# A change to a kernel

A Trainium2 kernel in Tile. Each change is traced through the code before it is run; then its result is given, and at the end why.

## The inputs

From the reference program:

~~~python
D_MODEL = 1024
BATCH = 1
SEQ = 512
DEPTH = 2
CHUNK = 64
N_A_LAYERS = DEPTH // 2
N_B_LAYERS = DEPTH - N_A_LAYERS
A_HEADS = 8
A_KEY_DIM = 128
A_VAL_DIM = D_MODEL // A_HEADS
A_FORGET_DIM = A_HEADS * A_KEY_DIM
A_IN_DIM = 2 * A_FORGET_DIM + 2 * D_MODEL
B_HEADS = 16
B_HEAD_DIM = D_MODEL // B_HEADS
B_DIM = B_HEADS * B_HEAD_DIM
B_PAST_CHUNKS = 8
B_BAND = (B_PAST_CHUNKS + 1) * CHUNK
REL_CLIP = 256
N_REL = REL_CLIP + CHUNK
FFN_DIM = -(-8 * D_MODEL // (3 * 256)) * 256
NORM_EPS = 1e-6
N_MOD = 6
MASK_VALUE = -1e30
MIN_FORGET = 1e-30
kernel_name = "yoco_hgrn2_chunk_band_attention_trunk"
_drawn_inputs = setup_inputs
def setup_inputs(seed: int = 0) -> dict:
    key = jax.random.key(seed)
    ks = jax.random.split(key, 24)
    f32 = jnp.float32
    nrm = lambda k, shape, s: jax.random.normal(k, shape, f32) * s
    D = D_MODEL
    return {
        "x": nrm(ks[0], (BATCH, SEQ, D), 1.0),
        "c": nrm(ks[1], (BATCH, D), 1.0),
        "mod_w": nrm(ks[2], (DEPTH, D, N_MOD * D), 0.5 * D ** -0.5),
        "mod_b": nrm(ks[3], (DEPTH, N_MOD * D), 0.02),
        "norm_mix": 1.0 + nrm(ks[4], (DEPTH, D), 0.02),
        "norm_ffn": 1.0 + nrm(ks[5], (DEPTH, D), 0.02),
        "ffn_w_in": nrm(ks[6], (DEPTH, D, 2 * FFN_DIM), D ** -0.5),
        "ffn_w_out": nrm(ks[7], (DEPTH, FFN_DIM, D), FFN_DIM ** -0.5),
        "a_w_in": nrm(ks[8], (N_A_LAYERS, D, A_IN_DIM), D ** -0.5),
        "a_w_out": nrm(ks[9], (N_A_LAYERS, D, D), D ** -0.5),
        "a_lb": nrm(ks[10], (N_A_LAYERS, A_FORGET_DIM), 1.0),
        "a_out_norm": 1.0 + nrm(ks[11], (N_A_LAYERS, A_VAL_DIM), 0.02),
        "kv_norm": 1.0 + nrm(ks[12], (D,), 0.02),
        "kv_mod_w": nrm(ks[13], (D, 2 * D), 0.5 * D ** -0.5),
        "kv_mod_b": nrm(ks[14], (2 * D,), 0.02),
        "kv_w": nrm(ks[15], (D, 2 * B_DIM), D ** -0.5),
        "b_w_q": nrm(ks[16], (N_B_LAYERS, D, B_DIM), D ** -0.5),
        "b_w_o": nrm(ks[17], (N_B_LAYERS, B_DIM, D), B_DIM ** -0.5),
        "b_rel_bias": nrm(ks[18], (N_B_LAYERS, N_REL, B_HEADS), 0.5),
        "final_norm": 1.0 + nrm(ks[19], (D,), 0.02),
    }
def setup_inputs(seed=0):
    import zlib
    import numpy as np
    out = dict(_drawn_inputs(seed))
    spreads = {}
    factors = {'norm_mix': 8.0,
     'norm_ffn': 6.835,
     'a_out_norm': 8.0,
     'kv_norm': 8.0,
     'kv_mod_b': 8.0,
     'b_rel_bias': 2.705,
     'final_norm': 2.838}
    for name, (base, spread) in spreads.items():
        noise = np.random.default_rng([zlib.crc32(name.encode()), seed]).standard_normal(out[name].shape)
        drawn = base * np.exp(spread * noise) if base else spread * noise
        out[name] = __import__('jax').numpy.asarray(drawn.astype(out[name].dtype))
    for name, factor in factors.items():
        out[name] = (out[name] * factor).astype(out[name].dtype)
    return out
~~~

## The kernel

This version passes the check below. Parts that the changes do not touch are left out, as marked.

~~~python
from contextlib import ExitStack
import numpy as np
import concourse.bass as bass
import concourse.tile as tile
from concourse import mybir
from concourse._compat import with_exitstack
F32 = mybir.dt.float32
F32R = mybir.dt.float32r
U8 = mybir.dt.uint8
AF = mybir.ActivationFunctionType
ALU = mybir.AluOpType
P = 128
D = 1024
S = 512
KT = D // P
NB = S // P
FF = 2816
FT = FF // P
AH = 8
BH = 16
BD = 64
NREL = 320
EPS = 1e-6
NEG = -1e30
MIN_FORGET = 1e-30
C_C = 0
C_MB = 8
C_KVB = C_MB + 96
C_NM = C_KVB + 16
C_NF = C_NM + 16
C_KVN = C_NF + 16
C_FIN = C_KVN + 8
C_LB = C_FIN + 8
C_ON = C_LB + 8
NCOL = C_ON + 1
FAST = (0, 1)
PLAIN = 4
# ... lines 38 to 44 stand in the diff
def trunk(ctx: ExitStack, tc: tile.TileContext, d, out):
    nc = tc.nc
    T, A, V, G = nc.tensor, nc.scalar, nc.vector, nc.gpsimd
    cst = ctx.enter_context(tc.tile_pool(name="cst", bufs=1))
    wp = ctx.enter_context(tc.tile_pool(name="wp", bufs=3))
    sm = ctx.enter_context(tc.tile_pool(name="sm", bufs=3))
    pp = ctx.enter_context(tc.tile_pool(name="pp", bufs=8, space=bass.MemoryType.PSUM))
    def bank(name):
        return pp.tile([P, S], F32, tag="ps", name=name)
    cols = cst.tile([P, NCOL], F32, tag="cols", name="cols")
    nc.sync.dma_start(cols, d["cols"])
# ... lines 56 to 63 stand in the diff
    V.memset(mean_col, 1.0 / D)
    eps = cst.tile([P, 1], F32, tag="eps", name="eps")
    V.memset(eps, EPS)
    nhalf = cst.tile([P, 8], F32, tag="nhalf", name="nhalf")
    V.memset(nhalf, -0.5)
    lb = cst.tile([P, AH], F32, tag="lb", name="lb")
    oml = cst.tile([P, AH], F32, tag="oml", name="oml")
    lbt = sm.tile([P, AH], F32, tag="lbt", name="lbt")
    V.tensor_sub(lbt, cols[:, C_LB:C_LB + AH], cols[:, C_LB:C_LB + AH])
    lbe = sm.tile([P, AH], F32, tag="lbe", name="lbe")
    A.activation(lbe, lbt, AF.Exp)
    lbr = sm.tile([P, AH], F32, tag="lbr", name="lbr")
    V.reciprocal(lbr, lbe)
    lbs = sm.tile([P, AH], F32, tag="lbs", name="lbs")
    V.tensor_mul(lbs, lbe, lbr)
    V.tensor_sub(lb, lbs, lbs)
    V.tensor_scalar(oml, lb, -1.0, 1.0, op0=ALU.mult, op1=ALU.add)
    cact = cst.tile([P, KT], F32, tag="cact", name="cact")
    csig = sm.tile([P, KT], F32, tag="csig", name="csig")
    A.activation(csig, cols[:, C_C:C_C + KT], AF.Sigmoid)
    V.tensor_mul(cact, cols[:, C_C:C_C + KT], csig)
    def by_transfer(key):
        return key[0] in [f"f{layer}" for layer in FAST] and key[1] == PLAIN - 1
    def split(raw, nk, n, nm, tag, key):
        wh = wp.tile([P, nk, n], F32R, tag=tag + "h", name=f"{nm}_h")
        wl = wp.tile([P, nk, n], F32R, tag=tag + "l", name=f"{nm}_l")
        A.activation(wh, raw, AF.Copy)
        if by_transfer(key):
            A.activation(wl, raw, AF.Copy, scale=-1.0)
            G.dma_start(out=wl, in_=raw, accum_op=ALU.add)
        else:
            low = V.tensor_sub(wl, raw, wh)
            if key[0] in ("av", "g", "zf", "q", "ao") or key[1] == "o":
                state["mods_after"] = low
        return wh, wl
# ... lines 99 to 101 left out
    state = {"loaded": 0, "split": 0, "used": 0}
    raws = {}
    LOAD_AHEAD, SPLIT_AHEAD = 2, 1
    def load(n):
        while state["loaded"] < min(n, len(plan)):
            key, src, nk, n_ = plan[state["loaded"]]
            nm = "_".join(str(x) for x in key)
            raws[key] = wp.tile([P, nk, n_], F32, tag="raw", name=f"r_{nm}")
            nc.sync.dma_start(raws[key], src)
            state["loaded"] += 1
    def fetch(i, ahead):
        load(i + LOAD_AHEAD + 1)
        if i + ahead + 1 < len(plan) and by_transfer(plan[i + ahead + 1][0]):
            ahead += 1
        while state["split"] < min(i + ahead + 1, len(plan)) and plan[state["split"]][0][-1] not in ("c1", "c2"):
            key, _, nk, n = plan[state["split"]]
            nm = "_".join(str(x) for x in key)
            raw = raws.pop(key)
            ready[key] = split(raw, nk, n, nm, "w", key)
            if key in shifts:
                sh = shifts[key]
                pa = sm.tile([P, S], F32, tag="et", name=f"wsh_{nm}", bufs=2)[:, 0:P]
                V.tensor_scalar_mul(pa, raw[:, 0, :], sh[:, 0:1])
                for kt in range(1, nk):
                    V.scalar_tensor_tensor(pa, raw[:, kt, :], sh[:, kt:kt + 1], pa, op0=ALU.mult, op1=ALU.add)
                partial[key] = pa
            state["split"] += 1
    def weight(key, ahead=SPLIT_AHEAD):
        assert plan[state["used"]][0] == key, (plan[state["used"]][0], key)
        fetch(state["used"], ahead)
        state["used"] += 1
        return ready.pop(key)
    def take(key):
        assert plan[state["used"]][0] == key, (plan[state["used"]][0], key)
        load(state["used"] + LOAD_AHEAD + 1)
        state["used"] += 1
        state["split"] = state["used"]
        return raws.pop(key)
    def mm3(ps, w, kt, u, start, stop):
        wh, wl = w
        uh, ul = u
        T.matmul(ps, wh[:, kt, :], uh, start=start, stop=False)
        T.matmul(ps, wh[:, kt, :], ul, start=False, stop=False)
        T.matmul(ps, wl[:, kt, :], uh, start=False, stop=stop)
    def proj(key, u, res, kts=range(KT)):
        w = weight(key)
        ps = bank("_".join(str(x) for x in key))
        for kt in range(KT):
            mm3(ps, w, kt, u[kt], kt == 0, kt == KT - 1)
            if kt == KT - 1:
                res.append(ps)
            yield
    def proj_tok(key, u, res):
        pss = [bank("_".join(str(x) for x in key) + f"_{b}") for b in range(NB)]
        for kp in range(KT // 2):
            wh, wl = weight(key + (kp,))
            for k2 in range(2):
                kt = 2 * kp + k2
                uh, ul = u[kt]
                for b in range(NB):
                    c = slice(b * P, (b + 1) * P)
                    T.matmul(pss[b], uh[:, c], wh[:, k2, :], start=kt == 0, stop=False)
                    T.matmul(pss[b], uh[:, c], wl[:, k2, :], start=False, stop=False)
                    T.matmul(pss[b], ul[:, c], wh[:, k2, :], start=False, stop=kt == KT - 1)
# ... lines 166 to 168 left out
    def usplit(pool, tag, src, nm):
        uh = pool.tile([P, S], F32R, tag=tag + "h", name=nm + "h")
        ul = pool.tile([P, S], F32R, tag=tag + "l", name=nm + "l")
        A.activation(uh, src, AF.Copy)
        V.tensor_sub(ul, src, uh)
        return uh, ul
    def square_into(acc, j, nm, c=slice(0, S)):
        if j == 0:
            A.activation(acc[:, c], h[0][:, c], AF.Square)
            return
        sq = sm.tile([P, S], F32, tag="sq", name=f"{nm}_sq{j}_{c.start}", bufs=2)
        if j < KT - 1 or nm == "n0":
            A.activation(sq[:, c], h[j][:, c], AF.Square)
        else:
            V.tensor_mul(sq[:, c], h[j][:, c], h[j][:, c])
        V.tensor_add(acc[:, c], acc[:, c], sq[:, c])
    def mean_square(acc, nm, b0=0, b1=NB):
        pst = bank(f"{nm}_ss{b0}")
        for b in range(b0, b1):
            T.matmul(pst[:, b:b + 1], acc[:, b * P:(b + 1) * P], mean_col, start=True, stop=True)
        return pst
    def rstd(pst, nm, b0=0, b1=NB):
        n = b1 - b0
        ms = sm.tile([P, NB], F32, tag="ms", name=f"{nm}_ms{b0}")
        A.activation(ms[:, 0:n], pst[:, b0:b1], AF.Identity, bias=eps)
        rs = sm.tile([P, NB], F32, tag="rs", name=f"{nm}_rs{b0}")
        G.tensor_tensor(rs[:, 0:n], ms[:, 0:n], nhalf[:, 0:n], op=ALU.pow)
        return rs
    def bcast(rs, nm, b0=0, b1=NB):
        n = b1 - b0
        dg = sm.tile([P, NB, P], F32, tag="ut", name=f"{nm}_dg{b0}", bufs=2)
        rb = bank(f"{nm}_rb{b0}")
        for b in range(n):
            V.tensor_scalar_mul(dg[:, b, :], ident, rs[:, b:b + 1])
            T.matmul(rb[:, b * P:(b + 1) * P], ones, dg[:, b, :], start=True, stop=True)
        return rb[:, 0:n * P]
    def rstd_bcast(pst, nm, b0=0, b1=NB):
        return bcast(rstd(pst, nm, b0, b1), nm, b0, b1)
    def scaled(j, a, nm):
        uh = cst.tile([P, S], F32R, tag=f"uh{j}", name=f"{nm}h{j}", bufs=1)
        ul = cst.tile([P, S], F32R, tag=f"ul{j}", name=f"{nm}l{j}", bufs=1)
        state["scaled"] = A.activation(uh, h[j], AF.Identity, scale=a)
        V.scalar_tensor_tensor(ul, h[j], a, uh, op0=ALU.mult, op1=ALU.subtract)
        return uh, ul
    def early_pair(keys, us, acc, nm):
# ... lines 214 to 220 left out
        pst = mean_square(acc, nm)
        go(EARLY[0], EARLY[1])
        rb = rstd_bcast(pst, nm)
        go(EARLY[1], KT)
        pb = bank(nm + "_b")
# ... lines 226 to 229 left out
        rbs = sm.tile([P, S], F32, tag="sq", name=nm + "_rbs", bufs=2)
        A.activation(rbs, rb, AF.Copy)
        outs = []
        for i, ps in enumerate(pss):
# ... lines 234 to 237 left out
    def modulated(pool, tag, j, rb, a, sh, nm):
        t = sm.tile([P, S], F32, tag="ut", name=f"{nm}_t{j}", bufs=2)
        V.scalar_tensor_tensor(t, h[j], a, rb, op0=ALU.mult, op1=ALU.mult)
        uh = pool.tile([P, S], F32R, tag=f"{tag}h{j}", name=f"{nm}h{j}", bufs=1)
        ul = pool.tile([P, S], F32R, tag=f"{tag}l{j}", name=f"{nm}l{j}", bufs=1)
# ... lines 243 to 245 left out
    def mod_vectors(names, extra=None):
        steps = [(vectors.index(v), j) for v in names for j in range(KT)]
        ahead = 2 if extra else 1
        rows, raw = {}, None
# ... lines 250 to 258 left out
        for n, (i, j) in enumerate(steps):
            load_row(n + ahead)
            if j == 0:
                raw = sm.tile([P, KT], F32, tag="mcol", name=f"mcol{i}", bufs=2)
# ... lines 263 to 270 left out
        for _ in gen:
# ... lines 272 to 276 left out
    def residual(j, ps, g, c=slice(0, S)):
# ... lines 278 to 295 left out
            state["mods_after"] = V.scalar_tensor_tensor(los[j][e], t, sh[:, k:k + 1], his[j][:, q, :],
                                                         op0=ALU.add, op1=ALU.subtract)
# ... lines 298 to 317 left out
    def ffn(layer, z0, u, g2, side, finish):
        nm = f"f{layer}"
        fast = layer in FAST
        with tc.tile_pool(name=nm, bufs=1) as fp:
# ... lines 322 to 330 left out
            def activated(n):
                if not fast or n == FT - 1:
                    return sm.tile([P, S], F32, tag="sq", name=f"{nm}_at{n}", bufs=2)
# ... lines 334 to 341 left out
                sg = sm.tile([P, S], F32, tag="ut", name=f"{nm}_s{n}", bufs=2)
# ... lines 343 to 381 left out
            if fast:
                pss = [bank(f"{nm}_o{n}_0") for n in range(2)]
                for ci, (k0, nk) in enumerate(chunks):
                    ws = [weight((nm, "o", n, ci)) for n in range(2)]
                    for kt in range(nk):
# ... lines 387 to 389 left out
                        for w, ps in zip(ws, pss):
                            mm3(ps, w, kt, a[k], k == 0, k == FT - 1)
                    for _ in range(2):
# ... lines 393 to 396 left out
            for n in range(2 if fast else 0, KT):
                ws = []
                cuts = (slice(0, S),) if n < KT - 1 or not layer else (slice(0, CUT), slice(CUT, S))
                for c in cuts:
                    ps = bank(f"{nm}_o{n}_{c.start}")
                    for ci, (k0, nk) in enumerate(chunks):
                        if c.start == 0:
                            ws.append(weight((nm, "o", n, ci)))
                        for kt in range(nk):
# ... lines 406 to 408 left out
                            mm3(ps[:, c], ws[ci], kt, [x[:, c] for x in a[k]], k == 0, k == FT - 1)
                        for _ in range(1 + (fast and ci == 0)):
# ... lines 411 to 414 left out
    def fast_tiles(fp, nm, slot, activated, kept, side):
        H = S // 2
        ops = {}
        def halves(key, raw, n_):
            wh = wp.tile([P, n_, 4, P], F32R, tag="wh", name=f"{key}_h")
            wl = wp.tile([P, n_, 4, P], F32R, tag="wl", name=f"{key}_l")
            A.activation(wh, raw, AF.Copy)
            V.tensor_sub(wl, raw, wh)
            return [(wh[:, i], wl[:, i]) for i in range(n_)]
        def prepare(n):
            m = f"{nm}_{n}"
            c1 = take((nm, n, "c1")).rearrange("p (o j) c -> p o j c", o=2)
            c2 = take((nm, n, "c2")).rearrange("p (o j) c -> p o j c", o=2)
            x1 = fp.tile([P, 2, 4, P], F32, tag="x1", name=f"{m}_x1")
            x2 = fp.tile([P, 2, 4, P], F32, tag="x2", name=f"{m}_x2")
            b11, b21, b22, b12 = c1[:, 0], c1[:, 1], c2[:, 0], c2[:, 1]
            t2, t1, t3, t4 = x1[:, 0], x1[:, 1], x2[:, 0], x2[:, 1]
            ops[n, 1], ops[n, 2] = halves(f"{m}_w1", c1, 2)
            V.tensor_sub(t1, b12, b11)
            V.tensor_sub(t2, b22, t1)
            yield
            ops[n, 6], ops[n, 5] = halves(f"{m}_w2", x1, 2)
            V.tensor_sub(t3, b22, b12)
            V.tensor_sub(t4, b21, t2)
            yield
            ops[n, 7], ops[n, 4] = halves(f"{m}_w3", x2, 2)
            yield
            ops[n, 3], = halves(f"{m}_w4", c2[:, 0:1], 1)
            yield
        def stream():
            for n in range(PLAIN, FT):
                yield from prepare(n)
        def product(n, i, ps, s, start, stop):
            wh, wl = ops.pop((n, i))
            for j in range(4):
                uh, ul = slot(j, s)
                f = start and j == 0
                T.matmul(ps, wh[:, j, :], uh, start=f, stop=False, skip_group_check=True)
                T.matmul(ps, wh[:, j, :], ul, start=False, stop=False, skip_group_check=True)
                T.matmul(ps, wl[:, j, :], uh, start=False, stop=stop and j == 3, skip_group_check=True)
        chunks = stream()
        done = {"n": 0}
        def ahead(upto):
            while done["n"] < upto and next(chunks, chunks) is not chunks:
                done["n"] += 1
        AHEAD = 2
        for i, n in enumerate(range(PLAIN, FT)):
            at = activated(n)
            r1, r2, r3 = (bank(f"{nm}_r{q}_{n}")[:, 0:H] for q in (1, 2, 3))
            pu = sm.tile([P, 2, H], F32, tag="ut", name=f"{nm}_pu{n}", bufs=2)
            qu = sm.tile([P, 2, H], F32, tag="et", name=f"{nm}_qu{n}", bufs=2)
# ... lines 466 to 469 left out
            A.activation(p1, r1, AF.Copy)
            product(n, 5, r2, 4, True, True)
            A.activation(p5, r2, AF.Copy)
            ahead(4 * i + 2 + AHEAD)
            product(n, 6, r1, 5, False, True)
            A.activation(u2, r1, AF.Copy)
# ... lines 476 to 480 left out
            A.activation(u3, r1, AF.Copy)
            ahead(4 * i + 4 + AHEAD)
            product(n, 3, r2, 7, False, True)
            V.tensor_add(row2, u3, p5)
            V.tensor_add(row1, r2, u2)
            V.tensor_mul(row1, row1, p1)
            product(n, 4, r1, 2, False, True)
            A.activation(p5, r1, AF.Silu)
            last = V.tensor_mul(row2, row2, p5)
            kept(n, at)
            if i % 3:
                state["mods_after"] = last
                next(side, None)
        state["mods_after"] = last
        fetch(state["used"] - 1, 1)
    mods = ctx.enter_context(ExitStack())
    mp = mods.enter_context(tc.tile_pool(name="mods", bufs=2))
    crow = mp.tile([P, D], F32, tag="crow", name="crow", bufs=1)
    mix = ctx.enter_context(ExitStack())
    hp = mix.enter_context(tc.tile_pool(name="hgrn", bufs=1))
# ... lines 501 to 527 stand in the diff
        mw = mrow.pop((j, v))
# ... lines 529 to 573 stand in the diff
        qq, f = early.get(p) or (hp.tile([P, 2, 2, S], F32, tag="qq", name=f"qq{p}", bufs=2),
                                 hp.tile([P, 2, S], F32, tag="f", name=f"f{p}", bufs=2))
        ks = hp.tile([P, 2, S], F32, tag="ks", name=f"ks{p}", bufs=2)
        sqs = []
        for e in range(2):
            hd = 2 * p + e
            sq = hp.tile([P, S], F32, tag="sgq", name=f"sgq{hd}", bufs=2)
            sqs.append(sq)
            if hd < 3:
                zf, q = f[:, e, :], qq[:, 0, e, :]
                bz, nbz, bq = (fb[:, r, c:c + 1] for r, c in ((0, 2 * hd), (1, 2 * hd), (0, 2 * hd + 1)))
                A.activation(sq, q, AF.Sigmoid, bias=bq)
                A.activation(ks[:, e, :], zf, AF.Sigmoid, scale=-1.0, bias=nbz)
                A.activation(f[:, e, :], zf, AF.Sigmoid, bias=bz)
            else:
                zf, q = zs[hd]
                A.activation(sq, q, AF.Sigmoid)
                A.activation(f[:, e, :], zf, AF.Sigmoid)
                A.activation(ks[:, e, :], zf, AF.Sigmoid, scale=-1.0)
        for e in range(2):
            hd = 2 * p + e
            if hd < 3:
                V.scalar_tensor_tensor(qq[:, 0, e, :], qq[:, 0, e, :], fb[:, 0, 2 * hd + 1:2 * hd + 2], sqs[e],
                                       op0=ALU.add, op1=ALU.mult)
            else:
                V.tensor_mul(qq[:, 0, e, :], zs[hd][1], sqs[e])
            if p:
                A.activation(f[:, e, :], f[:, e, :], AF.Identity, scale=oml[:, hd:hd + 1], bias=lb[:, hd:hd + 1])
                A.activation(ks[:, e, :], ks[:, e, :], AF.Identity, scale=oml[:, hd:hd + 1])
            else:
                V.tensor_scalar(f[:, e, :], f[:, e, :], oml[:, hd:hd + 1], lb[:, hd:hd + 1],
                                op0=ALU.mult, op1=ALU.add)
                V.tensor_scalar_mul(ks[:, e, :], ks[:, e, :], oml[:, hd:hd + 1])
        V.tensor_scalar_max(f, f, MIN_FORGET)
        V.tensor_mul(qq[:, 1], qq[:, 0], f)
        return qq, ks, f
    def core(p, qq, ks, f):
        qp = qq[:, 1]
        af = hp.tile([P, 2 * NB, 32], F32, tag="af", name=f"af{p}", bufs=1)
        G.memset(af, 0.0)
        mflat = af.rearrange("p n c -> p (n c)")
        def totals(hh, t):
            n = S // hh
            t2 = t.rearrange("p (n c) -> p n c", c=2)
            tn = hp.tile([P, n], F32, tag=f"t{hh}", name=f"t{p}_{hh}", bufs=1)
            V.tensor_mul(tn, t2[:, :, 0], t2[:, :, 1])
            return tn
        def advance(hh, t):
# ... lines 622 to 624 left out
            kv = ks.rearrange("p e (n c) -> p (e n) c", c=2 * hh)[:, :, 0:hh]
            V.tensor_mul(qv, qv, t2[:, :, 0:1].to_broadcast([P, n, hh]))
            state["mods_after"] = V.tensor_mul(kv, kv, t2[:, :, 1:2].to_broadcast([P, n, hh]))
        t = f.rearrange("p e s -> p (e s)")
        ps = bank(f"fine{p}_0")
        pv = ps.rearrange("p (n l c) -> p n l c", l=2, c=32)
        for b in range(NB):
            for e in range(2):
                for j in range(4):
                    c = b * P + 32 * j
                    T.matmul(pv[32 * j:32 * j + 32, e * NB + b, :, :], ks[:, e, c:c + 32], qq[:, :, e, c:c + 32],
                             start=True, stop=True)
        advance(1, t)
        t = totals(1, t)
        for l in range(2):
            V.copy_predicated(af, masks[:, l, :].rearrange("p (n c) -> p n c", c=32), pv[:, :, l, :])
        yield
        for l, hh in ((2, 2), (3, 4), (4, 8), (5, 16)):
            ps = bank(f"fine{p}_{hh}")
            for b in range(NB):
                for e in range(2):
                    for j in range(4):
                        c = b * P + 32 * j
                        o = (e * NB + b) * 32
                        T.matmul(ps[32 * j:32 * j + 32, o:o + 32], ks[:, e, c:c + 32], qp[:, e, c:c + 32],
                                 start=True, stop=True)
            advance(hh, t)
            t = totals(hh, t)
            V.copy_predicated(mflat, masks[:, l, :], ps[:, 0:256])
# ... lines 654 to 682 stand in the diff
        for e in range(2):
            for m in range(2):
                o = (2 * e + m) * P
                T.matmul(ps[:, o:o + P], ks[:, e, 256 * m:256 * m + P], qp[:, e, 256 * m + P:256 * m + 256],
                         start=True, stop=True)
        advance(128, t)
        A.activation(a128.rearrange("p e m c -> p (e m c)"), ps, AF.Copy)
        yield
        a256 = hp.tile([P, 2, 2, 256], F32, tag="a256", name=f"a256_{p}", bufs=1)
        for e in range(2):
            ps = bank(f"l256_{p}_{e}")
            for b in range(2):
                T.matmul(ps[:, 256 * b:256 * b + 256], ks[:, e, P * b:P * b + P], qp[:, e, 256:512],
                         start=True, stop=True)
            A.activation(a256[:, e].rearrange("p b c -> p (b c)"), ps, AF.Copy)
        yield
        ss = hp.tile([P, 2 * NB], F32, tag="oss", name=f"oss{p}", bufs=2)
        pso = []
        for e in range(2):
            hd = 2 * p + e
            po = bank(f"o{hd}")
            pso.append(po)
            vs = [vt[0][:, b, hd * P:(hd + 1) * P] for b in range(NB)]
            for j in range(NB):
                parts = [(ad[:, e, j, :], vs[j])]
                if j % 2:
                    parts.append((a128[:, e, j // 2, :], vs[j - 1]))
                if j >= 2:
                    parts += [(a256[:, e, b, (j - 2) * P:(j - 1) * P], vs[b]) for b in range(2)]
                for i, (l, r) in enumerate(parts):
                    T.matmul(po[:, j * P:(j + 1) * P], l, r, start=i == 0, stop=i == len(parts) - 1)
            for j in range(NB):
                sq = hp.tile([P, P], F32, tag="osq", name=f"osq{hd}_{j}", bufs=2)
                A.activation(sq, po[:, j * P:(j + 1) * P], AF.Square,
                             accum_out=ss[:, e * NB + j:e * NB + j + 1])
        ms = hp.tile([P, 2 * NB], F32, tag="oms", name=f"oms{p}", bufs=2)
        V.tensor_scalar(ms, ss, 1.0 / P, EPS, op0=ALU.mult, op1=ALU.add)
        rs = hp.tile([P, 2 * NB], F32, tag="ors", name=f"ors{p}", bufs=2)
        G.tensor_tensor(rs, ms, nhalf, op=ALU.pow)
        yield
        oes = []
        for e in range(2):
            hd = 2 * p + e
            oe = sm.tile([P, NB, P], F32, tag="et", name=f"oe{hd}", bufs=2)
            V.tensor_mul(oe, pso[e].rearrange("p (j c) -> p j c", c=P),
                         rs[:, e * NB:(e + 1) * NB].rearrange("p (j c) -> p j c", c=1).to_broadcast([P, NB, P]))
            oes.append(oe)
        yield
        yield
        for e in range(2):
            hd = 2 * p + e
            tp = bank(f"ot{hd}")
            for j in range(NB):
                T.transpose(tp[:, j * P:(j + 1) * P], oes[e][:, j, :], ident)
            A.activation(on[hd], tp, AF.Copy)
        yield
    CORE_STEPS = 13
    def gated(hd, sg):
        V.scalar_tensor_tensor(on[hd], on[hd], cols[:, C_ON:C_ON + 1], sg, op0=ALU.mult, op1=ALU.mult)
    def ysplit(hd):
        if hd % 4 == 0:
            ybuf["q"] = hp.tile([P, 4, S], F32R, tag="qq", name=f"yq{hd}", bufs=2)
# ... lines 745 to 747 left out
        else:
            t = hp.tile([P, 2, S], F32R, tag="ks" if hd % 4 == 2 else "f", name=f"yt{hd}", bufs=2)
            yh, yl = t[:, 0, :], t[:, 1, :]
        A.activation(yh, on[hd], AF.Copy)
        V.tensor_sub(yl, on[hd], yh)
        y.append((yh, yl))
# ... lines 754 to 758 left out
    def value_half(x):
        pss = []
        yield from proj_tok(("av", x), u, pss)
        if not x:
            vt.append(hp.tile([P, NB, D], F32, tag="vt", name="vt"))
        for b in range(NB):
            A.activation(vt[0][:, b, x * S:(x + 1) * S], pss[b], AF.Copy)
    vt = []
    def output_gate(hd):
        res = []
        yield from proj(("g", hd), u, res)
        sg = hp.tile([P, S], F32, tag="sgq", name=f"sgg{hd}", bufs=2)
# ... lines 771 to 773 left out
        else:
            late.append((hd, sg))
        yield
    def filler():
        yield from value_half(0)
        zs = {}
        for p, hds in ((1, (3,)), (2, (4, 5)), (3, (6, 7))):
            if p == 2:
                yield from value_half(1)
            for hd in GATES[p]:
                yield from output_gate(hd)
            for hd in hds:
                zs[hd] = []
                yield from proj(("zf", hd), u, zs[hd])
                yield from proj(("q", hd), u, zs[hd])
            gate[p] = gates(p, zs)
            yield
        for hd in range(4):
            if hd in GATES[4]:
                yield from output_gate(hd)
            ysplit(hd)
        for hd in range(4, AH):
            yield from output_gate(hd)
    late = []
    side = mod_vectors(("g1", "sc2", "sh2", "g2"), hp)
# ... lines 799 to 808 stand in the diff
            if next(fill, fill) is fill:
                pos = 1 << 30
                return
            pos += 1
            if pos >= MODS_FROM and pos % 5 == 0:
# ... lines 814 to 909 stand in the diff
        start, end = pos, ends[p]
        for i, _ in enumerate(core(p, *gate[p])):
            push(start + -(-(end - start) * (i + 1) * 8 // (CORE_STEPS * 7)))
        push(end + 9)
    push(1 << 29)
    for hd in (4, 5):
        ysplit(hd)
    drain(side)
    part = []
    for n in range(2):
        w, ps = weight(("ao", n)), bank(f"ao_{n}")
        part.append((w, ps))
        for kt in range(KT - 2):
            mm3(ps, w, kt, y[kt], kt == 0, False)
    for hd, sg in late:
        gated(hd, sg)
        ysplit(hd)
    acc = sm.tile([P, S], F32, tag="nacc", name="acc1", bufs=1)
    a_f = gain_scale(C_NF, mod["sc2"], "a_f0")
    shifts[("f0", 0, 0)] = shifts[("f0", 0, 1)] = mod["sh2"]
    us = []
    for n in range(KT):
        if n < len(part):
            w, ps = part[n]
            for kt in (KT - 2, KT - 1):
                mm3(ps, w, kt, y[kt], False, kt == KT - 1)
# ... lines 936 to 940 left out
        square_into(acc, n, "n1")
        us.append(scaled(n, a_f[:, n:n + 1], "us1"))
    z0, rb = early_pair((("f0", 0, 0), ("f0", 0, 1)), us, acc, "n1")
    mix.close()
    if 0 in FAST:
        u = rb, a_f, mod["sh2"]
    else:
        u = [modulated(up, "u", j, rb, a_f[:, j:j + 1], mod["sh2"][:, j:j + 1], "u1") for j in range(KT)]
        state["mods_after"] = state["modulated"]
    acc = sm.tile([P, S], F32, tag="nacc", name="acc2", bufs=1)
    us = []
    a_kv = cst.tile([P, KT], F32, tag="a_kv", name="a_kv")
    def finish(n, c):
        if n == 0:
            V.scalar_tensor_tensor(a_kv, mod["sck"], 1.0, cols[:, C_KVN:C_KVN + KT], op0=ALU.add, op1=ALU.mult)
        square_into(acc, n, "n2")
        us.append(scaled(n, a_kv[:, n:n + 1], "us2"))
    shifts[("k", 0)] = shifts[("k", 1)] = mod["shk"]
    with tc.tile_pool(name="mx", bufs=1) as mx:
        ffn(0, z0, u, mod["g2"], mod_vectors(("sck", "shk", "sc1b", "sh1b", "g1b"), mx), finish)
    a_q = gain_scale(C_NM + KT, mod["sc1b"], "a_q")
    z0, rb = early_pair((("k", 0), ("k", 1)), us, acc, "n2")
    ukv = [modulated(up, "u", j, rb, a_kv[:, j:j + 1], mod["shk"][:, j:j + 1], "ukv") for j in range(KT)]
    with tc.tile_pool(name="attn", bufs=1) as ap:
        uq = [modulated(ap, "uq", j, rb, a_q[:, j:j + 1], mod["sh1b"][:, j:j + 1], "uq") for j in range(KT)]
        vtb = ap.tile([P, NB, D], F32, tag="vtb", name="vtb")
# ... lines 967 to 973 left out
        zero = sm.tile([P, S], F32, tag="sq", name="zero", bufs=2)
        G.memset(zero, 0.0)
        klow = [[ap.tile([P, S], F32R, tag=f"kl{i}{e}", name=f"kl{i}{e}") for e in range(2)] for i in range(2)]
        for i in range(2):
            A.activation(klow[i][0][Q2], zero[Q2], AF.Copy)
            A.activation(klow[i][1][Q1], zero[Q1], AF.Copy)
        def qk(p):
            res = []
            if p < 2:
                pk = z0[p][0]
                A.activation(pk, pk, AF.Identity, bias=z0[p][1])
# ... lines 985 to 994 left out
            A.activation(ka[Q1], pk[Q1], AF.Copy)
            A.activation(kb[Q2], pk[Q2], AF.Copy)
            A.activation(ka[Q2], pk[Q1], AF.Copy)
            A.activation(kb[Q1], pk[Q2], AF.Copy)
# ... lines 999 to 1005 left out
            A.activation(ta[Q1], pq[Q1], AF.Copy, scale=sc)
            A.activation(tb[Q2], pq[Q2], AF.Copy, scale=sc)
            V.scalar_tensor_tensor(ta[Q2], pq[Q1], sc, ta[Q1], op0=ALU.mult, op1=ALU.subtract)
            V.scalar_tensor_tensor(tb[Q1], pq[Q2], sc, tb[Q2], op0=ALU.mult, op1=ALU.subtract)
            heads[2 * p] = (ta, ka, kla)
            heads[2 * p + 1] = (tb, kb, klb)
        def bvalue_half(x):
            pss = []
            yield from proj_tok(("bv", x), ukv, pss)
            for b in range(NB):
                A.activation(vtb[:, b, x * S:(x + 1) * S], pss[b], AF.Copy)
        def scores(hd, i):
            tq, kk, kl = heads[hd]
            n = P * (i + 1)
            nm = f"{hd}_{i}"
            ps = bank("s" + nm)
            c = slice(i * P, (i + 1) * P)
            T.matmul(ps[:, 0:n], tq[:, c], kk[:, 0:n], start=True, stop=False)
            T.matmul(ps[:, 0:n], tq[:, c], kl[:, 0:n], start=False, stop=True)
            s = sm.tile([P, S], F32, tag=("sq", "ut")[i % 2], name="sb" + nm, bufs=2)
            st = ap.tile([P, 4], F32, tag="st", name="st" + nm, bufs=4)
            V.tensor_tensor_reduce(s[:, 0:n], ps[:, 0:n], wb[hd % NWB][:, S - n:S], scale=1.0, scalar=-3e38,
                                   op0=ALU.add, op1=ALU.max, accum_out=st[:, 0:1])
# ... lines 1029 to 1031 left out
            state["mods_after"] = V.tensor_scalar_mul(s[:, 0:n], s[:, 0:n], st[:, 3:4])
# ... lines 1033 to 1064 left out
        def osplit(j, src):
            uh = ap.tile([P, S], F32R, tag=f"uqh{j}", name=f"oh{j}", bufs=1)
            ul = ap.tile([P, S], F32R, tag=f"uql{j}", name=f"ol{j}", bufs=1)
# ... lines 1068 to 1091 left out
        live = {}
# ... lines 1093 to 1117 left out
        acc = sm.tile([P, S], F32, tag="nacc", name="acc3", bufs=1)
# ... lines 1119 to 1136 left out
        z0, rb = early_pair((("f1", 0, 0), ("f1", 0, 1)), us, acc, "n3")
# ... lines 1138 to 1141 left out
    acc = sm.tile([P, S], F32, tag="nacc", name="acc4", bufs=1)
# ... lines 1143 to 1149 left out
    def finish(n, c):
# ... lines 1151 to 1160 left out
        def write():
            rb = bcast(got["rs"], "n4", 0, CUT // P)
            per = 4
            for j in range(0, KT, per):
                yo = wp.tile([P, per, CUT], F32, tag="raw", name=f"yo{j}")
# ... lines 1166 to 1170 left out
    def last_tokens():
# ... lines 1172 to 1175 left out
        pst = bank("n4_ss_last")
# ... lines 1177 to 1187 left out
        rs = sm.tile([P, NB], F32, tag="rs", name="n4_rs")
        G.tensor_tensor(rs[:, 0:nb], m2[:, 0:nb], nhalf[:, 0:nb], op=ALU.pow)
        for b in range(nb):
            yo = wp.tile([P, D], F32, tag="raw", name=f"yt{b}")
# ... lines 1192 to 1195 left out
def weight_plan(d):
# ... lines 1197 to 1199 left out
        for kp in range(KT // 2):
            plan.append((key + (kp,), src[kp], 2, S))
    def ffn(layer):
# ... lines 1203 to 1208 left out
        first = 2 if layer in FAST else 0
# ... lines 1210 to 1247 left out
def _layout(i):
# ... lines 1249 to 1282 left out
    for hh in FINE:
# ... lines 1284 to 1287 left out
        ms.append(np.tile(m, (4, 1)))
# ... lines 1289 to 1307 left out
~~~

## The check

Each version is built for the chip and then run in the instruction-level simulator with its race detector on. The run must end, and the outputs must be finite and agree with the reference within bounds. A version can fail by a data race, a semaphore race, a deadlock, NaN or inf, wrong values, a read of memory that it has not written, or a refusal by the build. The simulator fills memory that was never written with NaN and refuses most reads of bytes that still belong to an earlier tile. Tile gives a tile its slot at its first write; tiles of one tag take their slots in the order in which the code first writes them, while other ready work may be reordered; a deadlock over slots is found when the kernel is built.

## Change 1, to the kernel above

~~~diff
--- before.py
+++ after.py
@@ -38,7 +38,7 @@
 CUT, WRITE_AT = 256, 11
 FINE = (0, 1, 2, 4, 8, 16)
 V1_AFTER, CREDIT, RATES = 1, 3.0, (3.5, 16, 2.0, 56, 1.5)
-KEEP = 3
+KEEP = 5
 EARLY = (3, 5)
 GATES = {1: (), 2: (0,), 3: (1, 2), 4: (3,)}
 @with_exitstack
@@ -56,8 +56,6 @@
     ident = cst.tile([P, P], F32, tag="ident", name="ident")
     nc.sync.dma_start(ident, d["ident"])
     h = [cst.tile([P, S], F32, tag=f"h{j}", name=f"h{j}") for j in range(KT)]
-    for j in range(KT):
-        nc.sync.dma_start(h[j], d["xT"][j * P:(j + 1) * P, :])
     ones = cst.tile([P, P], F32, tag="ones", name="ones")
     V.memset(ones, 1.0)
     mean_col = cst.tile([P, 1], F32, tag="mean", name="mean")
@@ -501,27 +499,20 @@
     up = cst
     acc = sm.tile([P, S], F32, tag="nacc", name="acc0", bufs=1)
     first = [bank(f"first{i}") for i in range(6)]
-    NDEF, FB_AT = 6, 6
-    fall = hp.tile([P, 5, 6, P], F32, tag="vt", name="fall")
-    fraw, mrow, wfs, u, us_t = {}, {}, {}, {}, {}
+    fraw, mrow, wfs, u = {}, {}, {}, {}
     def load_mod(j, v):
         if v and j < 4:
             mrow[j, v] = hp.tile([P, D], F32, tag=("ks", "f")[j % 2], name=f"mrow{v}_{j}", bufs=2)
         elif v and j in (4, 6):
             t = hp.tile([P, 2, D], F32, tag="qq", name=f"mrow{v}_{j}", bufs=2)
-            mrow[j, 1], mrow[(5, 1) if j == 4 else (6, 0)] = t[:, 0, :], t[:, 1, :]
-        elif j == 7 or not v and j in (3, 5):
-            mrow[j, v] = mp.tile([P, D], F32, tag="mraw", name=f"mrow{v}_{j}", bufs=2)
-        elif not v and j < NDEF:
-            mrow[j, v] = hp.tile([P, D], F32, tag="f" if j == 1 else "ks", name=f"mrow{v}_{j}", bufs=2)
+            mrow[j, 1], mrow[j + 1, 1] = t[:, 0, :], t[:, 1, :]
+        elif not v:
+            pool, tag = ((hp, "mraw2"), (mp, "mraw"), (hp, "ks"))[(0, 0, 1, 1, 2, 2, 0, 0)[j]]
+            mrow[j, v] = pool.tile([P, D], F32, tag=tag, name=f"mrow{v}_{j}", bufs=2)
         nc.sync.dma_start(mrow[j, v], d["modw"][v, j])
     def load_first(j):
-        if j < 5:
-            fraw[j] = fall[:, j]
-        elif j == 5:
-            fraw[j] = hp.tile([P, 6, P], F32, tag="a256", name=f"first_r{j}")
-        else:
-            fraw[j] = wp.tile([P, 6, P], F32, tag="raw", name=f"first_r{j}")
+        tag = ("on0", "on1", "on2", "a256", "fr4", "fr5", "fr6", "on3")[j]
+        fraw[j] = hp.tile([P, 6, P], F32, tag=tag, name=f"first_r{j}")
         nc.sync.dma_start(fraw[j], d["a_first"][j])
     def mod_entry(j, v):
         raw = sm.tile([P, 1], F32, tag=f"m{v}", name=f"m{v}_{j}", bufs=4)
@@ -529,45 +520,39 @@
         V.scalar_tensor_tensor(mw, mw, 1.0, crow, op0=ALU.mult, op1=ALU.mult, accum_out=raw)
         r = sm.tile([P, 1], F32, tag=f"a{v}", name=f"a{v}_{j}", bufs=KT)
         if v:
-            V.scalar_tensor_tensor(r, raw, cols[:, C_NM + j:C_NM + j + 1], gb[:, j:j + 1], op0=ALU.mult, op1=ALU.add)
+            A.activation(r, raw, AF.Identity, scale=cols[:, C_NM + j:C_NM + j + 1], bias=gb[:, j:j + 1])
         else:
-            V.tensor_add(r, raw, cols[:, C_MB + j:C_MB + j + 1])
+            A.activation(r, raw, AF.Identity, bias=cols[:, C_MB + j:C_MB + j + 1])
         return r
     def high(j):
         wfs[j] = [wp.tile([P, 6, P], F32R, tag="w" + x, name=f"first{j}_{x}") for x in "hl"]
         A.activation(wfs[j][0], fraw[j], AF.Copy)
     def low(j):
         V.tensor_sub(wfs[j][1], fraw[j], wfs[j][0])
-    def prepare(j, a):
-        if j:
-            high(j)
-        if j < NDEF:
-            t = hp.tile([P, S], F32, tag=f"on{j}", name=f"u0_t{j}")
-            us_t[j] = t
-        else:
-            t = sm.tile([P, S], F32, tag="ut", name=f"u0_t{j}", bufs=2)
-        V.scalar_tensor_tensor(t, h[j], a, rb, op0=ALU.mult, op1=ALU.mult)
-        if j < NDEF:
-            uh = up.tile([P, S], F32R, tag=f"uh{j}", name=f"u00h{j}", bufs=1)
-            ul = up.tile([P, S], F32R, tag=f"ul{j}", name=f"u00l{j}", bufs=1)
-            A.activation(uh, t, AF.Copy)
-            if j:
-                low(j)
-            V.tensor_sub(ul, t, uh)
-            u[j] = (uh, ul)
-        else:
-            sh = mod_entry(j, 0)
-            low(j)
-            shifted(j, t, sh)
-    def shifted(j, t, sh):
+    def unnormed(j, a):
+        uh = up.tile([P, S], F32R, tag=f"uh{j}", name=f"u00h{j}", bufs=1)
+        ul = up.tile([P, S], F32R, tag=f"ul{j}", name=f"u00l{j}", bufs=1)
+        A.activation(uh, h[j], AF.Copy, scale=a)
+        low(j)
+        V.scalar_tensor_tensor(ul, h[j], a, uh, op0=ALU.mult, op1=ALU.subtract)
+        u[j] = (uh, ul)
+    def normed(j, a, sh):
+        t = sm.tile([P, S], F32, tag="ut", name=f"u0_t{j}", bufs=2)
+        V.scalar_tensor_tensor(t, h[j], a, rbs, op0=ALU.mult, op1=ALU.mult)
         uh = up.tile([P, S], F32R, tag=f"uh{j}", name=f"u0h{j}", bufs=1)
         ul = up.tile([P, S], F32R, tag=f"ul{j}", name=f"u0l{j}", bufs=1)
         A.activation(uh, t, AF.Identity, bias=sh)
         V.scalar_tensor_tensor(ul, t, sh, uh, op0=ALU.add, op1=ALU.subtract)
         u[j] = (uh, ul)
     def first_mm(j):
-        for i in range(6):
-            mm3(first[i], wfs[j], i, u[j], j == 0, j == KT - 1)
+        if j:
+            for i in range(6):
+                mm3(first[i], wfs[j], i, u[j], False, j == KT - 1)
+            return
+        (wh, wl), (uh, ul) = wfs[0], u[0]
+        for w, x in ((wh, uh), (wh, ul), (wl, uh)):
+            for i in range(6):
+                T.matmul(first[i], w[:, i, :], x, start=w is wh and x is uh, stop=False)
     vectors = ("sh1", "sc1", "g1", "sc2", "sh2", "g2", "sh1b", "sc1b", "g1b", "sh2b", "sc2b", "g2b", "shk", "sck")
     mod = {v: cst.tile([P, KT], F32, tag=f"mod_{v}", name=f"mod_{v}") for v in vectors[2:]}
     def gates(p, zs):
@@ -654,29 +639,31 @@
             yield
         adv = ad.rearrange("p e b c -> p (e b) c")
         ps = bank(f"l32_{p}")
-        pv = ps[:, 0:256].rearrange("p (n c) -> p n c", c=32)
-        for e in range(2):
-            for m in range(8):
-                r = 64 * (m % 2)
-                T.matmul(pv[r:r + 32, e * NB + m // 2, :], ks[:, e, 64 * m:64 * m + 32],
+        pv = ps[:, 0:128].rearrange("p (n c) -> p n c", c=32)
+        for m in range(8):
+            for e in range(2):
+                r = 64 * (m % 2) + 32 * e
+                T.matmul(pv[r:r + 32, m // 2, :], ks[:, e, 64 * m:64 * m + 32],
                          qp[:, e, 64 * m + 32:64 * m + 64], start=True, stop=True)
         advance(32, t)
         t = totals(32, t)
         for j in range(4):
             r = slice(32 * j, 32 * j + 32)
             A.activation(adv[r, :, r], af[r, :, :], AF.Copy)
-        for r in (0, 64):
-            A.activation(adv[r:r + 32, :, r + 32:r + 64], pv[r:r + 32], AF.Copy)
+        for e in range(2):
+            for r in (0, 64):
+                A.activation(ad[r:r + 32, e, :, r + 32:r + 64], pv[r + 32 * e:r + 32 * e + 32], AF.Copy)
         yield
         ps = bank(f"l64_{p}")
-        pv = ps.rearrange("p (n c) -> p n c", c=64)
-        for e in range(2):
-            for m in range(4):
-                T.matmul(pv[0:64, e * NB + m, :], ks[:, e, P * m:P * m + 64],
+        pv = ps[:, 0:256].rearrange("p (n c) -> p n c", c=64)
+        for m in range(4):
+            for e in range(2):
+                T.matmul(pv[64 * e:64 * e + 64, m, :], ks[:, e, P * m:P * m + 64],
                          qp[:, e, P * m + 64:P * m + P], start=True, stop=True)
         advance(64, t)
         t = totals(64, t)
-        A.activation(adv[0:64, :, 64:P], pv[0:64], AF.Copy)
+        for e in range(2):
+            A.activation(ad[0:64, e, :, 64:P], pv[64 * e:64 * e + 64], AF.Copy)
         yield
         ps = bank(f"l128_{p}")
         a128 = hp.tile([P, 2, 2, P], F32, tag="a128", name=f"a128_{p}", bufs=1)
@@ -799,10 +786,7 @@
     MODS_FROM = 55
     fill = filler()
     pos = 0
-    ends = [81]
-    for p in (2, 3):
-        ends.append(ends[-1] + 33 + 9 * len(GATES[p]))
-    ends.append(219)
+    ends = [88, 129, 174, 219]
     def push(upto):
         nonlocal pos
         while pos < upto:
@@ -814,96 +798,105 @@
                 next(side, None)
     with tc.manual_schedule():
         for j in range(KT):
-            load_mod(j, 1)
-            if j >= NDEF:
-                load_mod(j, 0)
+            load_mod(j, 1) if (j, 1) not in mrow else nc.sync.dma_start(mrow[j, 1], d["modw"][1, j])
+            nc.sync.dma_start(h[j], d["xT"][j * P:(j + 1) * P, :])
             load_first(j)
-        load_mod(0, 0)
+        for k in range(3):
+            load_mod(k, 0)
+        load(1)
         pcs = []
+        dcs = hp.tile([P, KT, P], F32, tag="on3", name="dc")
         for r in range(2):
-            dc = hp.tile([P, NB, P], F32, tag=f"on{6 + r}", name=f"dc{r}")
+            dc = dcs[:, NB * r:NB * r + NB, :]
             pcs.append(bank(f"crow{r}"))
             for k in range(NB):
                 V.tensor_scalar_mul(dc[:, k, :], ident, cact[:, NB * r + k:NB * r + k + 1])
                 T.matmul(pcs[r][:, k * P:(k + 1) * P], ones, dc[:, k, :], start=True, stop=True)
         gb = cst.tile([P, KT], F32, tag="gb", name="gb")
         V.scalar_tensor_tensor(gb, cols[:, C_MB + 8:C_MB + 16], 1.0, cols[:, C_NM:C_NM + KT], op0=ALU.add, op1=ALU.mult)
+        for _ in range(KEEP):
+            T.matmul(first[0][:, 0:256], ones, dcs[:, 0:2, :].rearrange("p k c -> p (k c)"), start=True, stop=True)
+        A.activation(crow[:, 0:S], pcs[0], AF.Copy)
+        A.activation(crow[:, S:S + 256], pcs[1][:, 0:256], AF.Copy)
+        V.tensor_copy(crow[:, S + 256:D], pcs[1][:, 256:S])
+        a1 = []
         for j in range(KT):
-            T.matmul(first[0][:, 0:256], ones, h[j][:, 0:256], start=True, stop=True)
-            square_into(acc, j, "n0")
-        for r in range(2):
-            A.activation(crow[:, r * S:(r + 1) * S], pcs[r], AF.Copy)
-        pst = mean_square(acc, "n0")
-        a0 = mod_entry(0, 1)
-        high(0)
-        for _ in range(KEEP):
-            T.matmul(first[0][:, 0:256], ones, h[0][:, 0:256], start=True, stop=True)
-        rs = rstd(pst, "n0")
-        low(0)
-        rb = bcast(rs, "n0")
-        prepare(0, a0)
-        for j in range(KT):
-            if j + 1 < KT:
-                prepare(j + 1, mod_entry(j + 1, 1))
-            if j == 1:
-                load_mod(1, 0)
-                load_mod(2, 0)
-                load(1)
-                load_mod(3, 0)
+            high(j)
+            a1.append(mod_entry(j, 1))
+            unnormed(j, a1[j])
             if j < KT - 1:
-                first_mm(j)
-        pa = hp.tile([P, 6, P], F32, tag="ad", name="first_pa")
-        shs = {0: mod_entry(0, 0)}
-        def complete(k):
-            if k + 1 < NDEF:
-                shs[k + 1] = mod_entry(k + 1, 0)
-            shifted(k, us_t[k], shs[k])
-        def shift_sums(k):
-            if k:
-                V.scalar_tensor_tensor(pa, fraw[k], shs[k], pa, op0=ALU.mult, op1=ALU.add)
-            else:
-                V.tensor_scalar_mul(pa, fraw[0], shs[0])
+                square_into(acc, j, "n0")
+            if j == KT - 2:
+                square_into(acc, j + 1, "n0")
+            if j:
+                first_mm(j - 1)
+            if j == KT - 1:
+                pst = mean_square(acc, "n0")
+                shs = [mod_entry(0, 0)]
+                rs = rstd(pst, "n0")
+        first_mm(KT - 1)
+        rbs = hp.tile([P, S], F32, tag="rbs", name="rbs")
+        shs.append(mod_entry(1, 0))
+        A.activation(rbs, bcast(rs, "n0"), AF.Copy)
+        for k in (2, 3):
+            load_mod(k + 1, 0)
+            shs.append(mod_entry(k, 0))
+        fetch(0, 0)
         early = {p: (hp.tile([P, 2, 2, S], F32, tag="qq", name=f"qq{p}", bufs=2),
                      hp.tile([P, 2, S], F32, tag="f", name=f"f{p}", bufs=2)) for p in range(2)}
         def evacuate(i):
             hd = i // 2
             A.activation(early[hd // 2][1][:, hd % 2, :] if i % 2 == 0 else early[hd // 2][0][:, 0, hd % 2, :],
                          first[i], AF.Copy)
+        def complete(k):
+            if k + 1 == len(shs) and k + 1 < KT:
+                load_mod(k + 1, 0) if (k + 1, 0) not in mrow else None
+                shs.append(mod_entry(k + 1, 0))
+            normed(k, a1[k], shs[k])
+        pa = hp.tile([P, 6, P], F32, tag="ad", name="first_pa")
+        def shift_sums(k):
+            if k:
+                V.scalar_tensor_tensor(pa, fraw[k], shs[k], pa, op0=ALU.mult, op1=ALU.add)
+            else:
+                V.tensor_scalar_mul(pa, fraw[0], shs[0])
+        def renorm(p, n):
+            b = rbs.rearrange("p (o s) -> p o s", o=1).to_broadcast([P, n, S])
+            for t in (early[p][1][:, 0:n, :], early[p][0][:, 0, 0:n, :]):
+                V.tensor_mul(t, t, b)
         complete(0)
-        fetch(0, 0)
-        first_mm(KT - 1)
+        evacuate(0)
+        evacuate(1)
         complete(1)
-        for i in range(4):
+        for i in range(2, 6):
             evacuate(i)
+        for kp in range(KT // 2):
+            push(8 * kp + 1)
+            for k in (2 * kp + 2, 2 * kp + 3):
+                if k < KT:
+                    complete(k)
+            push(8 * kp + 8)
         for k in range(KT):
-            push(4 * k + 1)
-            if k == 0:
-                evacuate(4)
-                evacuate(5)
-            if 1 < k + 2 < NDEF:
-                complete(k + 2)
-                if k + 4 < NDEF:
-                    load_mod(k + 4, 0)
-            if k < NDEF:
-                shift_sums(k)
-            if k == FB_AT:
-                pb = bank("first_b")
-                for i in range(6):
-                    T.matmul(pb[:, i:i + 1], pa[:, i, :], ones[:, 0:1], start=True, stop=True)
-                fb = cst.tile([P, 2, 6], F32, tag="fb", name="fb")
-                V.tensor_copy(fb[:, 0, :], pb[:, 0:6])
-                state["mods_after"] = V.tensor_scalar_mul(fb[:, 1, :], pb[:, 0:6], -1.0)
-            push(4 * k + 4)
+            shift_sums(k)
+            push(33 + 2 * k)
+        renorm(0, 2)
+        pb = bank("first_b")
+        for i in range(6):
+            T.matmul(pb[:, i:i + 1], pa[:, i, :], ones[:, 0:1], start=True, stop=True)
+        fb = cst.tile([P, 2, 6], F32, tag="fb", name="fb")
+        V.tensor_copy(fb[:, 0, :], pb[:, 0:6])
+        state["mods_after"] = V.tensor_scalar_mul(fb[:, 1, :], pb[:, 0:6], -1.0)
         fetch(state["used"], SPLIT_AHEAD)
         gate[0] = gates(0, None)
-        push(44)
+        renorm(1, 1)
         u = [u[j] for j in range(KT)]
+        push(56)
     masks = hp.tile([P, len(FINE), 256], U8, tag="masks", name="masks")
     mraw = hp.tile([P, len(FINE), 32], F32, tag="mraw", name="mraw")
     nc.sync.dma_start(mraw, d["masks"])
     G.tensor_copy(masks.rearrange("p l (n c) -> p l n c", c=32),
                   mraw.rearrange("p l (n c) -> p l n c", n=1).to_broadcast([P, len(FINE), 8, 32]))
-    on = [hp.tile([P, S], F32, tag=f"on{i}", name=f"on{i}") for i in range(AH)]
+    ons = [hp.tile([P, 2, S], F32, tag=f"on{i}", name=f"on{i}") for i in range(AH // 2)]
+    on = [ons[i // 2][:, i % 2, :] for i in range(AH)]
     ad = hp.tile([P, 2, NB, P], F32, tag="ad", name="ad")
     G.memset(ad, 0.0)
     for p in range(4):
~~~

### Trace

1. Hunks in order.
- `KEEP` 3 to 5: five warm-up matmuls into `first[0]`.
- The `h[j]` loads move into the manual block.
- `fall` and `us_t` go. `load_mod` is retagged ("mraw2", "mraw", "ks", "f", "qq"). `load_first` uses tags on0, on1, on2, a256, fr4, fr5, fr6, on3.
- The last step of `mod_entry` moves to ScalarE. New `unnormed` and `normed`. `first_mm(0)` is reordered.
- l32 and l64 outputs move to other PSUM partitions, with partition-shifting copies into `ad`.
- `ends` becomes fixed numbers.
- Manual block: `dcs` on tag "on3", `crow` copies split, `rbs`, `renorm`; after it, `on` as halves of four `ons` tiles.

2. Tag "on3" in `hp` (`bufs=1`), one slot. Code order: in the load loop at j=7, `load_first(7)` makes `fraw[7]` with tag "on3" and writes it with `nc.sync.dma_start(fraw[j], d["a_first"][j])`. After that loop, `dcs = hp.tile([P, KT, P], F32, tag="on3", name="dc")` is first written by `V.tensor_scalar_mul(dc[:, k, :], ident, ...)`. Tiles of one tag are first written in code order, so `fraw[7]` takes the slot and `dcs` needs its release.

3. Who reads `fraw[7]` last? `high(7)`, `low(7)`, and `shift_sums(7)`: `V.scalar_tensor_tensor(pa, fraw[k], shs[k], pa, ...)`. `shs[7]` comes from `mod_entry(7, 0)`, whose first line reads `crow`: `V.scalar_tensor_tensor(mw, mw, 1.0, crow, ...)`. `crow` is written from `pcs[0]` and `pcs[1]`, which come from `T.matmul(pcs[r][...], ones, dc[:, k, :], ...)`, which reads `dcs`. The chain is: write of `dcs` needs release of `fraw[7]`, which needs `shift_sums(7)`, which needs `shs[7]`, `crow`, `pcs`, and so the write of `dcs`. This is a data cycle, independent of how ready work is reordered. Neither tile passes a `bufs` argument, so the pool's single slot holds. Had `dcs` been written before `load_first(7)`, its readers (eight `pcs` matmuls, five warm-ups) would end early and no cycle would exist; the code writes them the other way round. The build meets a slot deadlock.

4. Other slot chains in `load_mod`. v=1: j=0,2 on "ks", j=1,3 on "f", j=4,6 on "qq" with halves for 5 and 7; the condition `(j, 1) not in mrow` sends j=5,7 to the plain `dma_start` into those halves, so all eight rows are written. v=0: k=0,1 on "mraw2" (two slots), 2,3 on "mraw", 4,5 on "ks", 6,7 on "mraw2". `load_mod(3,0)` and `load_mod(4,0)` come from the `(2, 3)` loop with k+1; `shs` then has 4 entries. `complete(3)` has k+1 = 4 = `len(shs)`, row (4,0) is in `mrow`, so no reload; `complete(4)`, `(5)`, `(6)` load rows 5, 6, 7. Rows 4, 5 on "ks" follow readers `mod_entry(0,1)` and `mod_entry(2,1)`, issued earlier. All of these hang on `crow`, so they are blocked by step 3 and add no cycle of their own.

5. Tag "ad": `pa` is written by `shift_sums(0)` and last read by the `first_b` matmuls; `ad` follows with `G.memset(ad, 0.0)` afterwards. Tags on0 to on2 and a256: `fraw[0..3]` are last read in `shift_sums`, ahead of `ons` and `a256` writes in `core`. These chains run forward.

6. PSUM banks, 8 slots of "ps". `first` takes 6, `pcs` 2; `pcs` release after the three `crow` copies, leaving two for `pst` and the `bcast` bank, which is copied out at once into `rbs`. `value_half(0)` needs 4 banks; all six `evacuate` calls are issued before `push(1)`. `pcs[1]` is read by ScalarE (0:256) and VectorE (256:512); the Trainium skill page "PSUM — Partial Sum Buffer" makes two readers of one bank and quadrant a collision, and Tile orders same-bank pairs of two engines within one tensor, which covers this pair.

7. `first_mm(0)`: for each of six banks the first write has `start=True` (wh, uh), then two more passes accumulate; j=1..6 come from `first_mm(j - 1)` and j=7 after the loop with stop. The warm-up writes `first[0][:, 0:256]` earlier, and the later start overwrites. Each bank holds one group.

8. Arithmetic. `unnormed` gives a·h split in two parts; `first` holds Wᵀ(a·h) per token column; `renorm` multiplies by `rbs` per token; `fb` now sums shifts over all eight k. `renorm(0, 2)` covers heads 0, 1 before `gates(0)`; `renorm(1, 1)` covers head 2 before `gates(1)`, reached in the filler after 32 + 16 yields. The pushes reach 33 + 14 = 47 before `fb` is defined, so `gates(1)`, run on the 49th `next`, falls in `push(56)`, after `fb` and `renorm(1, 1)`; the yield count of `proj_tok` sits in lines left out. `normed` rewrites tags uh/ul j after `first_mm` has read them, and `complete(2kp+2..3)` precedes the kp+1 trip. The values look consistent.

9. Operand legality. `A.activation(uh, h[j], AF.Copy, scale=a)` uses a pointer scale with Copy; the Trainium skill page "ScalarE activation tables: per-element evaluation and per-set limits" says Copy gets special operand handling and gives no detail, so a refusal is possible but not shown. l32: output rows r = 0, 32, 64, 96, 32 wide, column tiles matching start partitions; copies read from 32e + r into r, for example partitions 32:64 to 0:32 and 96:128 to 64:96. l64 reads 64:128 into 0:64. Head e lands in `ad[..., e, :, ...]` with block index m//2 or m, matching the earlier layout.

10. SBUF. Removed: "vt" stays 16 KiB through `vt` itself; on tags stay 8×2 = 4×4 KiB. Added in `hp`: fr4 to fr6 3×3 KiB, rbs 2 KiB, about 11 KiB. The total cannot be formed because several pools are in lines left out; an out-of-space refusal remains possible.

11. Weighing. The cycle of steps 2 and 3 rests wholly on printed lines and holds on every schedule. A refusal for space or for the Copy scale is possible and could come first, but neither is shown. The forecast is a slot deadlock on tag "on3", found at build.

Verdict before the run: it deadlocks (chance of passing: 5 in 100).

### Result

The version deadlocked.

~~~text
DeadlockException: Deadlock detected!
Tile af1_1388 (needed by I-1389, InstMemset from kernel.py::598) is waiting for a slot of tag 'af' of pool 'hgrn' (bufs=1); all of that tag's slots are held by af0_889.
Tile dc_177 (needed by I-179, InstTensorScalarPtr from kernel.py::813) is waiting for a slot of tag 'on3' of pool 'hgrn' (bufs=1); all of that tag's slots are held by first_r7_167.
Tile mrow0_4_503 (needed by I-504, InstDMACopy from kernel.py::512) is waiting for a slot of tag 'ks' of pool 'hgrn' (bufs=2); all of that tag's slots are held by mrow1_0_131, mrow1_2_141.
If the tiles on a line above must be live at the same time, raise bufs= for their tag or give some of them another tag.
  line 1296, in kernel: with tile.TileContext(nc) as tc:
~~~

## Trying a fix

Steps 2 and 3 found it: `dc_177` waits at line 813 for slot "on3", held by `first_r7_167`. The `mrow0_4_503` wait on "ks" follows through `crow`; `af1_1388` is likely downstream too. `dcs` needs an idle slot, and "vt" is free until `value_half(0)` ends.

~~~diff
--- before.py
+++ after.py
@@ -806,5 +806,5 @@
         load(1)
         pcs = []
-        dcs = hp.tile([P, KT, P], F32, tag="on3", name="dc")
+        dcs = hp.tile([P, KT, P], F32, tag="vt", name="dc")
         for r in range(2):
             dc = dcs[:, NB * r:NB * r + NB, :]
~~~

`dcs` no longer waits for `first_r7`, and its last readers, the five warm-ups, precede the first write of `vt`, so neither tag closes a cycle. The 4 KiB tile fits in the 16 KiB slot and adds no space. What remains is what the deadlock hid: the pointer scale with Copy, `push(56)` starting `side` inside the manual block, whose loading lines are left out, and the values. A pass is more likely than not. Chance of passing: 77 in 100.

The patched version read memory that it had not written, or went out of bounds.

~~~text
RuntimeError: Attempt to read data for sbuf tensor on0_883 (id: 207) accessed memory that's potentially conflicting with
  - first_r0_134 (line 515, id: 43)
~~~

### A second try, on top of the first

The first fault is gone; one it hid shows. A read of `on0_883` meets bytes of `first_r0_134`. `on[0]` is written only before the 13th yield of `core(0)`. Likely by the left-out loop counts, `filler` yields 32, 16, 1, 32, then 8 in `output_gate(0)`, so trip 90 runs `gated(0)`. The change starts `core(0)` at 56 with `ends[0]` 88, and its 12th yield pushes to 56 + ceil(32·96/91) = 90: the read is traced first. Before it was 44 + ceil(37·96/91) = 84. The 12th push must stay below 90. With 85 it is 56 + 31 = 87, leaving a small margin. The others hold: `gated(1)` at 132 and `gated(2)` at 141 come after cores 0 and 1, `gated(3)` at 183.

~~~diff
--- before.py
+++ after.py
@@ -787,5 +787,5 @@
     fill = filler()
     pos = 0
-    ends = [88, 129, 174, 219]
+    ends = [85, 129, 174, 219]
     def push(upto):
         nonlocal pos
~~~

`on[0]` is written before the push to 90 that follows the 13th yield, so `gated(0)` reads written data. `core(1)` then starts at 94, and its 12th yield pushes to 131, below 141; `core(2)` and `core(3)` keep starts 138 and 183, after `gates(2)` at 123 and `gates(3)` at 174. The counts rest partly on left-out lines, and the values and later races have not been shown yet, but a pass is likely. Chance of passing: 83 in 100.

The patched version passed the check.

The run confirms that `dcs` fits tag "vt" and that `ends[0]` at 85 removes the early read; the patched version was not run on a chip. Both edits cure their faults. Sharing the tag puts the first write of `vt` behind the last readers of `dcs`, which the code issues well before it; the new number adds no wait. They give up three trips of `filler` beside `core(0)`. The trip numbers were partly a guess at left-out lines, and 85 alone was tried. Nothing ties `ends` to `GATES`, so either list can break the other again.

## Why change 1 failed

The rule that decides the first fault comes from Tile and the check: a slot is given at first write, in code order within a tag, and it frees only after the last use of its tile. With `bufs=1`, a later tile whose data that reader needs can never be written. Before the change `dc` sat on tags on6 and on7, where no earlier tile held the slot.

The second fault has another rule: what a read sees follows from the order in which the code issues it against the write. `gated` works in place on `on[hd]`, and a generator, `filler`, most likely issues it: the call would sit in the left-out lines of `output_gate`, and the message names the tile but not the reader. When its trip comes before the step of `core` that fills `on[hd]`, no dependency can put the write first, and the read meets the bytes of the slot's earlier tile. Before the change, `ends[0]` at 81 and a start at 44 kept the twelfth push at 84, by the same count six trips short of that read.

On a chip. The build stops while the instructions are being ordered, so no program exists and nothing reaches a chip.

The trace in hindsight. Steps 2 and 3 decided the first fault, and step 3 named one way out of the cycle; the tag "vt" is another. Step 1 noted that `ends` becomes fixed numbers, and no step checked them against `GATES`. The yield counts of step 8 carry on to trip 90 (49 + 32 + 9), which is where the second fault likely lay; the run after the first patch showed such a read, and the pass with 85 agrees with the count. Step 4's reading that the "ks" rows merely hang on `crow` matches the message. The patched version keeps the same pointer scale on Copy, the partition-shifted copies and `renorm`, and it adds no space. So the space doubt of step 10 and the refusal doubt of step 9 are settled for the build and simulator, and step 8's claim that the values are consistent is borne out together with the new `ends[0]`. Step 8's yield count and step 10's total rested on left-out lines.

To carry over. When a change puts more tiles on one tag than it has slots, find which tile the code writes first, then check that the last use of that tile does not depend on data made from the tile that waits for its slot. When it also renumbers how generators interleave, recount that each read is issued after its write.
